# A change to a kernel

A Trainium2 kernel in raw Bass. Each change is traced through the code before it is run; then its result is given, and at the end why.

## The inputs

From the reference program:

~~~python
D_MODEL = 1024
BATCH = 1
SEQ = 512
DEPTH = 2
CHUNK = 64
N_META = 16
HEAD_DIM = 64
N_Q_HEADS = D_MODEL // HEAD_DIM
N_KV_HEADS = N_Q_HEADS // 4
GROUP = N_Q_HEADS // N_KV_HEADS
WINDOW = 128
WINDOW_CHUNKS = WINDOW // CHUNK
CONV_CH = D_MODEL
CONV_K = 31
D_FF = ((8 * D_MODEL // 3 + 127) // 128) * 128
Q_W = N_Q_HEADS * HEAD_DIM
KV_W = N_KV_HEADS * HEAD_DIM
P_IN = 2 * CONV_CH + Q_W + 2 * KV_W + 2 * D_MODEL
EPS = 1e-6
NEG = -1e30
kernel_name = "hybrid_conformer_swa_sink_meta"
_drawn_inputs = setup_inputs
def setup_inputs(seed: int = 0) -> dict:
    key = jax.random.key(seed)
    ks = jax.random.split(key, 24)
    nrm = lambda k, shape, s: jax.random.normal(k, shape, jnp.float32) * s
    gain = lambda k, shape: 1.0 + nrm(k, shape, 0.05)
    return {
        "x": nrm(ks[0], (BATCH, SEQ, D_MODEL), 1.0),
        "meta_tokens": nrm(ks[1], (N_META, D_MODEL), 1.0),
        "ffn1_norm": gain(ks[2], (DEPTH, D_MODEL)),
        "ffn1_w_in": nrm(ks[3], (DEPTH, D_MODEL, 2 * D_FF), D_MODEL ** -0.5),
        "ffn1_w_out": nrm(ks[4], (DEPTH, D_FF, D_MODEL), D_FF ** -0.5),
        "mix_norm": gain(ks[5], (DEPTH, D_MODEL)),
        "w_in": nrm(ks[6], (DEPTH, D_MODEL, P_IN), D_MODEL ** -0.5),
        "gate_bias": nrm(ks[7], (DEPTH, 2 * D_MODEL), 0.02),
        "conv_w": nrm(ks[8], (DEPTH, CONV_K, CONV_CH), CONV_K ** -0.5),
        "conv_b": nrm(ks[9], (DEPTH, CONV_CH), 0.02),
        "conv_ln_g": gain(ks[10], (DEPTH, CONV_CH)),
        "conv_ln_b": nrm(ks[11], (DEPTH, CONV_CH), 0.02),
        "conv_w_out": nrm(ks[12], (DEPTH, CONV_CH, D_MODEL), CONV_CH ** -0.5),
        "q_norm": gain(ks[13], (DEPTH, HEAD_DIM)),
        "k_norm": gain(ks[14], (DEPTH, HEAD_DIM)),
        "attn_sinks": nrm(ks[15], (DEPTH, N_Q_HEADS), 0.5),
        "attn_w_out": nrm(ks[16], (DEPTH, Q_W, D_MODEL), Q_W ** -0.5),
        "w_out": nrm(ks[17], (DEPTH, D_MODEL, D_MODEL), D_MODEL ** -0.5),
        "ffn2_norm": gain(ks[18], (DEPTH, D_MODEL)),
        "ffn2_w_in": nrm(ks[19], (DEPTH, D_MODEL, 2 * D_FF), D_MODEL ** -0.5),
        "ffn2_w_out": nrm(ks[20], (DEPTH, D_FF, D_MODEL), D_FF ** -0.5),
    }
def setup_inputs(seed=0):
    import zlib
    import numpy as np
    out = dict(_drawn_inputs(seed))
    spreads = {}
    factors = {'gate_bias': 8.0,
     'conv_b': 3.191,
     'conv_ln_b': 6.589,
     'q_norm': 8.0,
     'k_norm': 8.0,
     'attn_sinks': 8.0}
    for name, (base, spread) in spreads.items():
        noise = np.random.default_rng([zlib.crc32(name.encode()), seed]).standard_normal(out[name].shape)
        drawn = base * np.exp(spread * noise) if base else spread * noise
        out[name] = __import__('jax').numpy.asarray(drawn.astype(out[name].dtype))
    for name, factor in factors.items():
        out[name] = (out[name] * factor).astype(out[name].dtype)
    return out
~~~

## The kernel

This version passes the check below. Parts that the changes do not touch are left out, as marked.

~~~python
from contextlib import ExitStack
import concourse.bass as bass
from concourse import mybir
F32, F32R = mybir.dt.float32, mybir.dt.float32r
ACT = mybir.ActivationFunctionType
ALU = mybir.AluOpType
AX = mybir.AxisListType
P = 128
DEPTH, D, SEQ, META = 2, 1024, 512, 16
CHUNK, HD, CONV_K = 64, 64, 31
FF = 2816
NT = META + SEQ
NH = NT // 2
LAST = DEPTH - 1
KD, KF = D // P, FF // P
CHUNKS = ((0, 7), (7, 14), (14, KF))
STAGES = 2 * DEPTH
KP = KD // 2
# ... lines 19 to 21 left out
PAD = CHUNK - META
# ... lines 23 to 33 left out
A, B, GA, GB = "a", "b", "ga", "gb"
# ... lines 35 to 53 left out
U_A, U_S12, U_S43, U_A22 = (0, 8), (2, 10), (4, 12), (6, 7)
BASE_UNITS, MORE_UNITS = 8, 6
T1, T3, T2, T4, B21, B22, B11 = range(7)
PRODUCT = {"P1": (U_A, 0, B11), "P2": (U_A, 1, B21), "P3": (U_S43, 0, B22), "P4": (U_A22, 0, T4),
# ... lines 58 to 78 left out
ORDER = tap_order()
# ... lines 80 to 107 left out
REGION = regions()
def tensor_order():
    for s in range(STAGES):
        for c, (a, b) in enumerate(CHUNKS):
            for j in range(s * KF + a, s * KF + b):
                yield "P1", j
# ... lines 114 to 129 left out
def freed(j, part):
    s, c, i = chunk_of(j)
    product = {"A": "P2", "S12": "P6", "S43": "P7", "A22": "P4"}[part]
# ... lines 133 to 137 left out
    if after_mixer:
        m = {"A": 6, "S12": 7, "S43": 5, "A22": 4}[part]
        return USED["mix", s // 2, B_MO + m] if i or part == "A22" else 0
    if i == 0:
        return USED[product, j - 1]
    if part == "A22":
        return USED[product, j - 3]
    s, c, _ = chunk_of(j - 2)
    return USED["out", s, c, {"A": 6, "S12": 7, "S43": 5}[part]]
# ... lines 147 to 150 left out
def mix_freed(l, n):
# ... lines 152 to 155 left out
    if REGION[(2 * l + 1) * KF - 1] == 0:
        return USED[("P7", "P2", "P6")[n - 1], (2 * l + 1) * KF - 1]
    return USED["out", 2 * l, len(CHUNKS) - 1, n + 4]
def block_source(n):
# ... lines 160 to 168 left out
    return "w_in", (({A: 0, B: O_B, GA: O_GA, GB: O_GB}[kind] + j * P, P),)
def build(nc, x, params, qk_gain, sinks, pairs, outs7, outs8, mixes, out):
    rows = lambda w: w.rearrange("l (k p) n -> p l k n", p=P)
    ctx = ExitStack()
    with ctx:
        def sb(name, shape, dt=F32, at=ctx):
            return at.enter_context(nc.sbuf_tensor(name, shape, dt))
        def sem(name):
            return ctx.enter_context(nc.semaphore(name))
        resid = sb("resid", [P, KD, NT])
        shared = ExitStack()
        x7h, x7l = sb("x7h", [P, KP, 7 * NH], F32R, shared), sb("x7l", [P, KP, 7 * NH], F32R, shared)
# ... lines 181 to 184 left out
        wha = sb("wha", [P, BASE_UNITS, KP, P], F32R)
        whole = ExitStack()
        wfa = sb("wfa", [P, BASE_UNITS, KP, P], at=whole)
        whole.close()
        wla = sb("wla", [P, BASE_UNITS, KP, P], F32R)
# ... lines 190 to 192 left out
        ident, ones = sb("ident", [P, P]), sb("ones", [P, P])
# ... lines 194 to 208 left out
        whb = sb("whb", [P, MORE_UNITS, KP, P], F32R, ffn)
        whole = ExitStack()
        wfb = sb("wfb", [P, MORE_UNITS, KP, P], at=whole)
        whole.close()
        wlb = sb("wlb", [P, MORE_UNITS, KP, P], F32R, ffn)
        raw = sb("raw", [P, 2, 4 * KP, P], at=ffn)
# ... lines 215 to 226 left out
        sb("spare", [P, (MORE_UNITS * 2 * KP * P + 8 * KP * P) - (KD * NT + U_SLOTS * (CONV_K - 1 + NT)
                         + 2 * (PAD + NT) + 2 * NT + NCH * HD + 4 * P)], at=mix)
        gates_at = ExitStack()
        ga, gb = sb("ga", [P, KD, NT], at=gates_at), sb("gb", [P, KD, NT], at=gates_at)
# ... lines 231 to 234 left out
        acc_m, sq_m = pflat[:, 0:NT], pflat[:, NT:3 * NT].rearrange("p (s n) -> p s n", s=2)
        qsq = pflat[:, 0:2 * NT].rearrange("p (n j) -> p n j", j=2)
        po = ctx.enter_context(nc.psum_tensor("po", [P, 4, 512], F32))
        pstat = ctx.enter_context(nc.psum_tensor("pstat", [P, 2, 512], F32))
# ... lines 239 to 241 left out
        def score(i, h):
            return pstat[:, h, i * WK:(i + 1) * WK]
        scr = pstat[:, :, 0:SB * WK].rearrange("p h (i k) -> p h i k", k=WK)
        def s_win(i, h):
            a = i * WK + h * META
            return pstat[:, h, a:a + WIN]
        def s_meta(i, h):
            a = i * WK + (1 - h) * WIN
            return pstat[:, h, a:a + META]
        def drops(l, which):
            return l == LAST and which == 2
# ... lines 253 to 262 left out
        def pieces(post):
            return [(0, META, SEQ)] if post else [(h, h * NH, NH) for h in range(2)]
        def half(post):
            return SEQ // 2 if post else NH
        def units(bufs, u, n):
            t, u = (bufs[0], u) if u < BASE_UNITS else (bufs[1], u - BASE_UNITS)
            return t[:, u:u + n, :, :].rearrange("p u k c -> p (u k) c")
        hi_units, lo_units, f32_units = (wha, whb), (wla, wlb), (wfa, wfb)
# ... lines 271 to 281 left out
        def scratch(j):
            w = of_pair(j)[1]
            return tmp[:, 0:2 * w], tmp[:, 2 * w:4 * w], tmp[:, 4 * w:6 * w], tmp[:, 6 * w:7 * w], tmp[:, 7 * w:8 * w]
        def x7_scratch(s, kp):
# ... lines 286 to 291 stand in the diff
            last = s * KF + CHUNKS[c][1] - 1
            return (s * len(CHUNKS) + c) * KD + m + 1, OUT_UNITS[1 - REGION[last]][m % 3], CHUNKS[c][1] - CHUNKS[c][0]
        def out_load(s, c, m):
            return (s * len(CHUNKS) + c) * (3 if m % 3 < 2 else 2) + m // 3 + 1
        def mix_units(bufs, n):
            return units(bufs, MIX_UNITS[n % 4], 2)
# ... lines 298 to 301 left out
        def two(ap):
            return ap.rearrange("p (h n) -> p h n", h=2)
        def two1(ap):
            return ap.rearrange("p k (h n) -> p (k h) n", h=2)
# ... lines 306 to 312 stand in the diff
        ob_in, ob_hi, ob_lo = [sem(f"ob_in{s}") for s in range(3)], sem("ob_hi"), sem("ob_lo")
        b_done, t_step, x7_hi, x7_lo = sem("b_done"), sem("t_step"), sem("x7_hi"), sem("x7_lo")
        e1_done, e5_done, e6_done = sem("e1_done"), sem("e5_done"), sem("e6_done")
        c11_taken, c12_taken = sem("c11_taken"), sem("c12_taken")
# ... lines 317 to 321 left out
        x_in = [sem(f"x_in{k}") for k in range(KD)]
# ... lines 323 to 325 left out
        x_hi, x_sq, x_lo = sem("x_hi"), sem("x_sq"), sem("x_lo")
        acc_done = sem("acc_done")
        stat_ready, std_ready, rms_ready = sem("stat_ready"), sem("std_ready"), sem("rms_ready")
# ... lines 329 to 345 left out
        ln_std, ln_r, ln_y, ln_silu, ln_hi, ln_lo = (
            sem(f"ln_{n}") for n in ("std", "r", "y", "silu", "hi", "lo"))
# ... lines 348 to 352 left out
        def norm(l, which):
            return l * 3 + which
# ... lines 355 to 365 left out
        def _(sp):
            def load_x(k):
                sp.dma_start(resid[:, k, :], x[:, k, :]).then_inc(x_in[k], 16)
            def load_pair(j):
                j0, j1 = run_of(j)
# ... lines 371 to 378 stand in the diff
                sp.dma_start(raw[:, j % 2, 0:KP, :], pairs[j, :, 0:KP, :]).then_inc(raw22_in[j % 2], 16)
            def load_out(s, c, m):
                count, u, k = out_block(s, c, m)
                sp.wait_ge(blk_used, out_freed(s, c, m))
# ... lines 383 to 385 left out
                sp.dma_start(units(f32_units, u, 2)[:, 0:k, :], src).then_inc(ob_in[m % 3], 16)
# ... lines 387 to 405 left out
            for l in range(DEPTH):
                stage(2 * l)
                for g in range(GROUPS):
                    sp.wait_ge(kn_ready, l * GROUPS + g + 1)
                    sp.dma_start(kn[HD:P, PAD:], kn[0:HD, PAD:]).then_inc(kn_dup, 16)
                sp.wait_ge(blk_used, USED["mix", l, B_CONV])
# ... lines 412 to 414 left out
            for m in range(KD):
                sp.wait_ge(res_done, (STAGES * len(CHUNKS) - 1) * KD + m + 1)
                sp.dma_start(out[:, m, :], resid[:, m, META:]).then_inc(fin_out, 16)
            sp.wait_ge(fin_out, 16 * KD)
        @block.gpsimd
        def _(pool):
            nc.gpsimd.memset(eps64[:, :], HD * EPS).then_inc(const_done, 1)
            nc.gpsimd.memset(ident[:, :], 0.0).then_inc(const_done, 1)
            nc.gpsimd.memset(ones[:, :], 1.0).then_inc(const_done, 1)
            nc.gpsimd.memset(eps1[:, :], EPS).then_inc(const_done, 1)
            pool.wait_ge(const_done, 4)
# ... lines 426 to 432 stand in the diff
                pool.wait_ge(a22_neg, j)
                pool.dma_start(units(lo_units, U_A22[REGION[j]], 1), pairs[j, :, 0:KP, :], accum_op=ALU.add)\
                    .then_inc(a22_lo[j % 2], 16)
            def mix_hi(l, n):
                pool.wait_ge(blk_used, mix_freed(l, n))
                pool.dma_start(mix_units(hi_units, n), mixes[l * NBLK + n, :, :, :]).then_inc(w_hi[n % 4], 16)
            def mix_lo(l, n):
                pool.wait_ge(w_neg, l * NBLK + n + 1)
                pool.dma_start(mix_units(lo_units, n), mixes[l * NBLK + n, :, :, :], accum_op=ALU.add)\
                    .then_inc(w_lo[n % 4], 16)
            def stage(s):
                for c, (ta, tb) in enumerate(CHUNKS):
                    j0, j1 = s * KF + ta, s * KF + tb
                    more = j1 < run_of(j0)[1]
                    for j in range(j0, j1):
                        if j + 2 < j1:
                            base_lo(j + 2)
                        if j + 1 < j1:
                            base22_lo(j + 1)
                    if more:
# ... lines 453 to 477 stand in the diff
                mix_lo(l, 0)
                mix_hi(l, 1)
                for n in range(2, NBLK):
                    mix_hi(l, n)
                    mix_lo(l, n - 1)
                    if n == B_MO + 5:
                        base_lo((2 * l + 1) * KF)
                mix_lo(l, NBLK - 1)
                base22_lo((2 * l + 1) * KF)
                base_lo((2 * l + 1) * KF + 1)
                stage(2 * l + 1)
        @block.scalar
        def _(act):
            func = nc.scalar.activation
            act.dma_start(prm[:, :, :], params).then_inc(prm_in, 16)
            act.dma_start(qk[:, :], qk_gain).then_inc(par_in, 16)
            act.dma_start(sink[:, :, :, :], sinks).then_inc(par_in, 16)
            def neg(l, n):
# ... lines 496 to 499 left out
                func(mix_units(lo_units, n), mix_units(hi_units, n).bitcast(F32), ACT.Copy, scale=-1.0)\
                    .then_inc(w_neg, 1)
            def base_hi(j):
                act.wait_ge(raw_in[j % 2], 16 * (j // 2 + 1))
                if freed(j, "A"):
# ... lines 505 to 511 stand in the diff
            def base22_hi(j):
                act.wait_ge(raw22_in[j % 2], 16 * (j // 2 + 1))
                if freed(j, "A22"):
                    act.wait_ge(blk_used, freed(j, "A22"))
                hi = units(hi_units, U_A22[REGION[j]], 1)
                func(hi, raw[:, j % 2, 0:KP, :], ACT.Copy).then_inc(a22_hi, 1)
                if j == 0:
                    return
                act.wait_ge(a22_hi, j + 1)
                func(units(lo_units, U_A22[REGION[j]], 1), hi.bitcast(F32), ACT.Copy, scale=-1.0)\
                    .then_inc(a22_neg, 1)
            def sum_hi(j, part):
                act.wait_ge(s_sum, 4 * j + 2 * part + 2)
                u = (U_S12, U_S43)[part][REGION[j]]
                func(units(hi_units, u, 2), units(f32_units, u, 2), ACT.Copy).then_inc(s_hi, 1)
            def out_hi(s, c, m):
# ... lines 528 to 531 left out
                func(units(hi_units, u, 2)[:, 0:k, :], units(f32_units, u, 2)[:, 0:k, :], ACT.Copy).then_inc(ob_hi, 1)
            def copy_e1(j):
                act.wait_ge(blk_used, USED["P1", j])
                act.wait_ge(c12_taken, j)
                func(scratch(j)[4], x_bank(j), ACT.Copy).then_inc(e1_done, 1)
            def copy_e5(j):
                act.wait_ge(blk_used, USED["P5", j])
                act.wait_ge(c22_taken, j)
                func(scratch(j)[3], z_bank(j), ACT.Copy).then_inc(e5_done, 1)
            def copy_e6(j):
                act.wait_ge(blk_used, USED["P6", j])
                act.wait_ge(c11_taken, j + 1)
                func(scratch(j)[4], x_bank(j), ACT.Copy).then_inc(e6_done, 1)
            def silu(j):
                act.wait_ge(gate_done, 2 * j + 2)
                act.wait_ge(h_done, j)
                func(scratch(j)[1], scratch(j)[0], ACT.Silu).then_inc(silu_done, 1)
            def inner_hi(j):
                act.wait_ge(h_done, j + 1)
                a, w = of_pair(j)
                func(hh[:, chunk_of(j)[2], a:a + 2 * w], scratch(j)[2], ACT.Copy, scale=-1.0).then_inc(h_hi, 1)
            def x7_parts(l, which, s, m, gain):
                n = norm(l, which)
                a, w = of_pair(s * KF)
# ... lines 556 to 562 stand in the diff
                     scale=gain).then_inc(b_done, 1)
# ... lines 564 to 576 stand in the diff
            def gain_of(row, m):
                if row is None:
# ... lines 579 to 585 stand in the diff
            def outer(l, m, which, row):
                lw, ww = (l, which) if which < 3 else (l + 1, 0)
                if lw == DEPTH:
                    return
# ... lines 590 to 594 left out
            def ffn(l, f):
                s = 2 * l + f
                last_chunk = len(CHUNKS) - 1
                for c, (ta, tb) in enumerate(CHUNKS):
                    j0, j1 = s * KF + ta, s * KF + tb
                    more = j1 < run_of(j0)[1]
# ... lines 601 to 617 stand in the diff
                            sum_hi(j + 1, 0)
                        copy_e1(j)
                        if j + 2 < j1:
                            base_hi(j + 2)
                        elif j + 1 == j1:
                            out_hi(s, c, 0)
                            if more:
                                base_hi(j1)
                        copy_e5(j)
                        if j + 1 < j1:
                            sum_hi(j + 1, 1)
                        else:
                            out_hi(s, c, 1)
                        copy_e6(j)
                        if j + 1 < j1:
                            base22_hi(j + 1)
                        inner_hi(j - 1)
                    out_hi(s, c, 2)
                    silu(j1 - 1)
                    inner_hi(j1 - 1)
                    if more:
                        sum_hi(j1, 0)
                        base22_hi(j1)
                        sum_hi(j1, 1)
                    for m in range(KD):
                        if m:
                            out_hi(s, c, m + 2)
                        if m == KD - 1 and more:
                            base_hi(j1 + 1)
# ... lines 647 to 654 left out
            func(negm[:, 0, 0:1], eps1[:, :], ACT.Copy).then_inc(pt_ready, 1)
            act.wait_ge(prm_in, 16)
            for m in range(KD):
                act.wait_ge(x_in[m], 16)
# ... lines 659 to 667 stand in the diff
                if b == 0 and i < lead(l):
                    return
                if i == (lead(l) if b == 0 else 0):
                    act.wait_ge(m_ready, (l * GROUPS + g) * NBAT + b + 1)
# ... lines 672 to 694 left out
            def head_std(l, g):
                act.wait_ge(qk_stat, l * GROUPS + g + 1)
                func(qstd[:, lead(l):, :], qss[:, lead(l):, :], ACT.Sqrt, bias=eps64[:, :]).then_inc(qstd_ready, 1)
                func(two(t0[0:HD, :]), pstat[0:HD, :, 0:NH], ACT.Sqrt, bias=eps1[0:HD, :],
# ... lines 699 to 702 left out
            def fill_tanh(l, g, i):
                kind, j = FILL[g][i - 3]
                if kind == A:
# ... lines 706 to 709 left out
                else:
                    buf, row = (ga, R_GA) if kind == GA else (gb, R_GB)
# ... lines 712 to 714 left out
            def square_q(l, g, j):
                act.wait_ge(out_taken, tile(l, T_MIX) + g * GB_N + j + 3)
                a = first(l == LAST)
                func(qsq[:, a:, j], qb[:, a:, j], ACT.Square).then_inc(qsq_ready, 1)
            for l in range(DEPTH):
                ffn(l, 0)
                for g in range(GROUPS):
# ... lines 722 to 740 left out
                    func(t0[0:HD, :], kvp[0:HD, PAD:], ACT.Square).then_inc(ksq_ready, 1)
# ... lines 742 to 784 left out
                for k in range(KD):
                    act.wait_ge(ln_d, l * KD + k + 1)
                    act.wait_ge(ln_acc, l * LN_SUMS + KD - 1 + max(k - 1, 0))
                    func(sq_m[:, k % 2, a:], cv[:, k, a:], ACT.Square).then_inc(ln_sq, 1)
# ... lines 789 to 792 left out
                func(cols(t0[:, :], post), bank(pstat, post), ACT.Sqrt, bias=eps1[:, :], scale=1.0 / D)\
# ... lines 794 to 809 left out
                for m in range(KD):
                    neg(l, B_MO + 3 + m)
                    if m == 1:
                        base_hi(j0)
                    if m == 2:
                        sum_hi(j0, 0)
                    if m == 3:
                        sum_hi(j0, 1)
                    if m == 5:
                        base22_hi(j0)
                    if m == 7:
                        base_hi(j0 + 1)
# ... lines 822 to 825 left out
        def _(pe):
            mm, tr = nc.tensor.matmul, nc.tensor.transpose
            def products(l, n, out_slot, kt, mh_, ml_, begin=True, last=True, before=None, mid=None,
                         k0=0, done=True, post=False):
                s, turn = mix_turn(l, n)
                wh, wl = mix_units(hi_units, n), mix_units(lo_units, n)
                pe.wait_ge(w_lo[s], turn * 16)
                for k in range(k0, kt):
                    if before:
                        before(k)
                    if mid and k == (kt - 2 if before else kt // 2):
                        mid()
                    for p, (w, v) in enumerate(((wh, mh_), (wh, ml_), (wl, mh_))):
                        for h, t, width in pieces(post):
                            ins = mm(po[:, 2 * out_slot + h, 0:width], w[:, k, :],
                                     v[:, k, t:t + width],
                                     start=begin and k == 0 and p == 0,
                                     stop=last and k == kt - 1 and p == 2, skip_group_check=True)
                if done:
                    ins.then_inc(blk_used, 1)
            def seventh(name, j, bank, begin=True, ks=range(KP), before=None):
                part, at, operand = PRODUCT[name]
                u, w = part[REGION[j]] + at, of_pair(j)[1]
                hi, lo = units(hi_units, u, 1), units(lo_units, u, 1)
                cols7 = slice(operand * w, (operand + 1) * w)
                for kp in ks:
                    if before:
                        before(kp)
                    for p, (a, b) in enumerate(((hi, x7h), (hi, x7l), (lo, x7h))):
                        ins = mm(bank, a[:, kp, :], b[:, kp, cols7], start=begin and kp == 0 and p == 0,
                                 stop=kp == KP - 1 and p == 2, skip_group_check=True)
                if KP - 1 in ks:
                    ins.then_inc(blk_used, 1)
            def free(l, t):
# ... lines 860 to 869 stand in the diff
                pe.wait_ge(s_lo, 2 * j + 2)
                pe.wait_ge(e6_done, j + 1)
                pe.wait_ge(c12_taken, j + 1)
                seventh("P7", j, x_bank(j), begin=False)
            def last_product(j):
                pe.wait_ge(*((a22_lo[j % 2], 16 * ((j + 1) // 2)) if j else (first_lo, 2)))
                pe.wait_ge(c22_taken, j + 1)
                seventh("P4", j, x_bank(j), begin=False)
            def out_products(s, c, m, ks):
                count, u, n = out_block(s, c, m)
                hi, lo = units(hi_units, u, 2), units(lo_units, u, 2)
                j0 = s * KF + CHUNKS[c][0]
                post = s == STAGES - 1
                for k in ks:
                    if m == 0 and k >= n - 2:
                        pe.wait_ge(h_lo, j0 + k + 1)
                    for p, (a, b) in enumerate(((hi, hh), (hi, hl), (lo, hh))):
                        for h, t, width in pieces(post):
                            ins = mm(po[:, 2 * ps(m) + h, 0:width], a[:, k, :], b[:, k, t:t + width],
                                     start=k == 0 and p == 0, stop=k == n - 1 and p == 2, skip_group_check=True)
                if n - 1 in ks:
                    ins.then_inc(blk_used, 1)
            def ffn(l, f):
                s, which = 2 * l + f, 2 * f
                for c, (ta, tb) in enumerate(CHUNKS):
# ... lines 895 to 901 left out
                    for j in range(j0, j1):
                        X, Y, Z = x_bank(j), y_bank(j), z_bank(j)
                        opening = j == s * KF
                        if j == j0:
# ... lines 906 to 916 stand in the diff
                            pe.wait_ge(s_lo, 2 * j + 1)
                            bank_free(7)
                            if j:
# ... lines 920 to 929 stand in the diff
                            seventh("P2", j, Y)
                            if j == j0:
                                bank_free(7)
                                pe.wait_ge(c12_taken, j)
# ... lines 934 to 936 left out
                            seventh("P5", j, Z)
                        pe.wait_ge(e1_done, j + 1)
                        seventh("P6", j, X, begin=False)
# ... lines 940 to 943 left out
                        seventh("P3", j, Z, begin=False)
# ... lines 945 to 961 left out
            mm(ptr[:, 0:1], ident[:, :], ones[:, 0:1], start=True, stop=True).then_inc(pv_done, 1)
            def head_stats(l, g):
# ... lines 964 to 966 left out
                for pos in range(lead(l), NPOS):
                    mm(qss[:, pos, :], qsq[:, tok0(pos):tok0(pos) + CHUNK, :].rearrange("p n j -> p (n j)"),
                       halves[:, :], start=True, stop=True)
                for h in range(2):
                    mm(pstat[0:HD, h, 0:NH], ones[0:HD, 0:HD], t0[0:HD, h * NH:(h + 1) * NH],
# ... lines 972 to 977 left out
            def scores(l, g, b):
# ... lines 979 to 983 left out
                for i in range(lead(l) if b == 0 else 0, SB):
# ... lines 985 to 987 left out
                    if pos:
                        c = (pos - 1) * CHUNK
                        for h, r in enumerate(rows_of):
                            mm(s_win(i, h), q[r, :], kn[r, c:c + WIN], start=True, stop=True)
                    for h, r in enumerate(rows_of):
                        ins = mm(s_meta(i, h), q[r, :], kn[r, PAD:PAD + META], start=True, stop=True)
                ins.then_inc(s_ready, 1)
# ... lines 995 to 1008 left out
            def mix_values(l, g, pos):
# ... lines 1010 to 1019 left out
                if pos:
                    for h in range(2):
                        mm(dst[h * HD:(h + 1) * HD], vw[:, pos - 1, :], cut(pt[:, h, :]), start=True,
                           stop=False, skip_group_check=True)
                mm(dst, vm[:, :], cut(ptm[:, :]), start=pos == 0, stop=True,
                   skip_group_check=True).then_inc(pv_done, 1)
            def mixer_in(l):
                for g in range(GROUPS):
# ... lines 1028 to 1030 left out
                    before = g - 1
# ... lines 1032 to 1038 left out
                    if g:
                        mids[0] = do(lambda: V(6, before), lambda: T(7, before))
                        ends[0] = do(lambda: V(7, before), lambda: T(8, before))
                        mids[1] = do(lambda: V(8, before))
                    else:
                        mids[0] = do(lambda: stat(l, 1))
                    for i in range(GB_N):
# ... lines 1046 to 1049 left out
                        products(l, B_MIX + n, ps(n), KD, xh, xl, mid=mids.get(i),
                                 before=x_tile(l, 1) if n == 0 else None, post=short(l, g, i))
# ... lines 1052 to 1067 left out
            for l in range(DEPTH):
# ... lines 1069 to 1072 left out
                def ln_sum(count, done):
                    pe.wait_ge(ln_acc, l * LN_SUMS + count)
                    for h, t, width in pieces(post):
                        ins = mm(pstat[:, h, 0:width], ones[:, :], acc_m[:, t:t + width],
                                 start=True, stop=True)
                    ins.then_inc(done, 1)
# ... lines 1079 to 1083 left out
                for m in range(KD):
                    free(l, T_CONV + m)
                    products(l, B_CONV + m, ps(m), KD, xh, xl, post=post,
                             before=(lambda k: pe.wait_ge(ln_lo, l * KD + k + 1)) if m == 0 else None)
                for m in range(KD):
                    free(l, T_MO + m)
                    products(l, B_MO + m, ps(m), KD, mh, ml, post=post,
                             before=(lambda k: pe.wait_ge(mg_lo, l * KD + k + 1)) if m == 0 else None)
                ffn(l, 1)
        @block.vector
        def _(dve):
            tt, ts, stt = nc.vector.tensor_tensor, nc.vector.tensor_scalar, nc.vector.scalar_tensor_tensor
            flat = lambda ap: ap.rearrange("p k n -> p (k n)")
            def at(ap, m, t=0):
                return flat(ap[:, bass.ds(m, 1), t:])
            for h in range(2):
# ... lines 1100 to 1106 stand in the diff
                n = norm(l, which)
                dve.wait_ge(x_hi, l * KD + m + 1)
                stt(xl[:, m, :], resid[:, m, :], gain, xh[:, m, :].bitcast(F32), ALU.mult, ALU.subtract)\
                    .then_inc(x_lo, 1)
# ... lines 1111 to 1117 stand in the diff
                a, w = of_pair(s * KF)
                kp, odd = divmod(m, 2)
                scr7 = x7_scratch(s, kp)
                part = lambda i, o=1: scr7[:, i * w:(i + o) * w]
                b12 = part(7)
                k = s * KP + kp
                dve.wait_ge(b_done, s * KD + m + 1)
                if not odd:
                    tt(part(T1), part(B11), b12, ALU.subtract).then_inc(t_step, 1)
# ... lines 1127 to 1129 left out
                tt(part(T3), part(B22), b12, ALU.subtract).then_inc(t_step, 1)
                dve.wait_ge(t_step, 4 * k + 1)
                stt(part(T2), part(T1), -1.0, part(B22), ALU.mult, ALU.subtract).then_inc(t_step, 1)
                dve.wait_ge(t_step, 4 * k + 3)
                stt(part(T4), part(T2), -1.0, part(B21), ALU.mult, ALU.subtract).then_inc(t_step, 1)
                dve.wait_ge(x7_hi, 2 * k + 1)
                tt(x7l[:, kp, 4 * w:7 * w], part(B21, 3), x7h[:, kp, 4 * w:7 * w].bitcast(F32), ALU.subtract)\
                    .then_inc(x7_lo, 1)
                dve.wait_ge(x7_hi, 2 * k + 2)
                tt(x7l[:, kp, 0:4 * w], part(T1, 4), x7h[:, kp, 0:4 * w].bitcast(F32), ALU.subtract)\
# ... lines 1140 to 1142 left out
            def sum12(j):
                dve.wait_ge(raw_in[j % 2], 16 * (j // 2 + 1))
                dve.wait_ge(raw22_in[j % 2], 16 * (j // 2 + 1))
                tile4 = lambda i: raw[:, j % 2, i * KP:(i + 1) * KP, :]
                s12 = units(f32_units, U_S12[REGION[j]], 2)
                if freed(j, "S12"):
                    dve.wait_ge(blk_used, freed(j, "S12"))
                tt(s12[:, 0:KP, :], tile4(0), tile4(3), ALU.add).then_inc(s_sum, 1)
                dve.wait_ge(s_sum, 4 * j + 1)
                tt(s12[:, KP:, :], tile4(1), s12[:, 0:KP, :], ALU.add).then_inc(s_sum, 1)
            def sum43(j):
                tile4 = lambda i: raw[:, j % 2, i * KP:(i + 1) * KP, :]
                s12 = units(f32_units, U_S12[REGION[j]], 2)
                s43 = units(f32_units, U_S43[REGION[j]], 2)
# ... lines 1157 to 1159 left out
                tt(s43[:, 0:KP, :], tile4(2), s12[:, KP:, :], ALU.add).then_inc(s_sum, 1)
                tt(s43[:, KP:, :], tile4(1), tile4(3), ALU.add).then_inc(s_sum, 1)
            def sum_lo(j, part):
                dve.wait_ge(s_hi, 2 * j + part + 1)
                if part == 0:
                    dve.wait_ge(s_sum, 4 * j + 3)
                u = (U_S12, U_S43)[part][REGION[j]]
                tt(units(lo_units, u, 2), units(f32_units, u, 2), units(hi_units, u, 2).bitcast(F32), ALU.subtract)\
                    .then_inc(s_lo, 1)
            def out_lo(s, c, m):
                if m >= KD:
                    return
                count, u, k = out_block(s, c, m)
# ... lines 1173 to 1186 stand in the diff
                if l == 0:
                    dve.wait_ge(prm_in, 16)
                    dve.wait_ge(par_in, 32)
                    tt(gkq[:, :], qk[:, 0:DEPTH], qk[:, DEPTH:], ALU.mult).then_inc(gkq_done, 1)
# ... lines 1191 to 1203 left out
                ts(lsink[:, :, :], lsink[:, :, :], -1.0, None, ALU.mult)
                ts(lp[:, :, R_GA:R_GB + 1], lp[:, :, R_GA:R_GB + 1], 0.5, None, ALU.mult).then_inc(lay, 1)
# ... lines 1206 to 1208 left out
            def rms_of(l, which):
                dve.wait_ge(std_ready, norm(l, which) + 1)
                t = first(drops(l, which))
                nc.vector.reciprocal(rms[:, t:], t0[:, t:]).then_inc(rms_ready, 1)
            def gate_sum(j, h):
                w = of_pair(j)[1]
                g, copy = scratch(j)[0][:, h * w:(h + 1) * w], scratch(j)[4]
                if h == 0:
# ... lines 1217 to 1221 left out
                    tt(g, y_bank(j), copy, ALU.add).then_inc(c11_taken, 1)
                else:
                    dve.wait_ge(blk_used, USED["P3", j])
                    dve.wait_ge(e6_done, j + 1)
                    tt(g, z_bank(j), copy, ALU.add).then_inc(c12_taken, 1)
            def gate_norm(j, h):
# ... lines 1228 to 1230 left out
                tt(g, g, rms[:, a + h * w:a + (h + 1) * w], ALU.mult).then_inc(gate_done, 1)
            def up2(j):
# ... lines 1233 to 1237 left out
                tt(scratch(j)[2][:, w:], x_bank(j), scratch(j)[3], ALU.add).then_inc(c22_taken, 1)
            def inner(j):
                w = of_pair(j)[1]
                _, silu, h, _, _ = scratch(j)
                dve.wait_ge(blk_used, USED["P4", j])
                dve.wait_ge(silu_done, j + 1)
                tt(h[:, 0:w], x_bank(j), silu[:, 0:w], ALU.mult).then_inc(c21_taken, 1)
                dve.wait_ge(c22_taken, j + 1)
                tt(h[:, w:], h[:, w:], silu[:, w:], ALU.mult).then_inc(h_done, 1)
            def inner_lo(j):
# ... lines 1248 to 1250 left out
                stt(hl[:, i, a:a + 2 * w], scratch(j)[2], -1.0, hh[:, i, a:a + 2 * w].bitcast(F32), ALU.mult,
                    ALU.subtract).then_inc(h_lo, 1)
            def ffn(l, f):
                s = 2 * l + f
                post = s == STAGES - 1
                for c, (ta, tb) in enumerate(CHUNKS):
                    j0, j1 = s * KF + ta, s * KF + tb
                    more = j1 < run_of(j0)[1]
                    for j in range(j0, j1):
                        if j == s * KF:
# ... lines 1261 to 1266 left out
                            dve.wait_ge(rms_ready, norm(l, 2 * f) + 1)
# ... lines 1268 to 1270 left out
                            continue
# ... lines 1272 to 1301 left out
                    if last and lw < DEPTH:
                        nc.vector.memset(acc_m, 0.0).then_inc(acc_done, 2)
                    for m in range(KD):
# ... lines 1305 to 1316 left out
                        stt(cols(t0[:, :], post), slot(ps(m), post), 0.5, cols(rms[:, :], post), ALU.mult, ALU.mult)\
# ... lines 1318 to 1320 left out
                        tt(resid[:, m, a:], resid[:, m, a:], t0[:, a:], ALU.add).then_inc(res_done, 1)
# ... lines 1322 to 1325 left out
            def mixer_out(l):
                j0 = (2 * l + 1) * KF
                post = l == LAST
                nc.vector.memset(acc_m, 0.0).then_inc(acc_done, 2)
                for m in range(KD):
# ... lines 1331 to 1336 left out
                    stt(cols(resid[:, m, :], post), slot(ps(m), post), 0.5, cols(resid[:, m, :], post), ALU.mult,
                        ALU.add).then_inc(out_taken, 1)
                    x7_operands(l, 2, 2 * l + 1, m)
            def taps(l, begin, last):
                a = first(l == LAST)
                for j, k in ORDER[begin:last]:
                    u = ub[:, j % U_SLOTS, k + a:k + NT]
                    w = lp[:, j, R_CW + k:R_CW + k + 1]
                    if k == 0:
                        dve.wait_ge(u_ready, l * KD + j + 1)
                        ts(cv[:, j, a:], u, w, lp[:, j, R_CB:R_CB + 1], ALU.mult, ALU.add).then_inc(conv_step, 1)
                    else:
                        dve.wait_ge(conv_step, l * KD * CONV_K + STEP_OF[j, k - 1])
                        stt(cv[:, j, a:], u, w, cv[:, j, a:], ALU.mult, ALU.add).then_inc(conv_step, 1)
            def take(l, g, i):
# ... lines 1352 to 1357 left out
                else:
                    kind, j = FILL[g][i - 3]
                    if kind == A:
                        if j >= U_SLOTS:
                            dve.wait_ge(conv_step, l * KD * CONV_K + STEP_OF[j - U_SLOTS, CONV_K - 1])
                        stt(two(ub[:, j % U_SLOTS, CONV_K - 1:]), slot(ps(n)), 0.5, two(rms[:, :]),
                            ALU.mult, ALU.mult).then_inc(out_taken, 1)
                        return
                    dst = t1[:, :] if kind == B else (ga if kind == GA else gb)[:, j, :]
                post = short(l, g, i)
                tt(cols(dst, post), slot(ps(n), post), cols(rms[:, :], post), ALU.mult).then_inc(out_taken, 1)
            def glu(l, g, i):
# ... lines 1370 to 1374 left out
                stt(u, t1[:, :], 1.0, u, ALU.add, ALU.mult).then_inc(u_ready, 1)
                return 1
            def head_rms(l, g):
# ... lines 1378 to 1382 left out
                ts(nqrms[:, :, :], qrms[:, :, :], -1.0, None, ALU.mult)
# ... lines 1384 to 1388 left out
            def row_max(l, g, b):
# ... lines 1390 to 1404 left out
                tt(negm[:, :, :], negm[:, :, :], ns, ALU.min).then_inc(neg_step, 1)
                dve.wait_ge(neg_step, n + 1)
                tt(sdif[:, :, :], negm[:, :, :], ns, ALU.subtract).then_inc(m_ready, 1)
            def norm_p(l, g, b):
                n = (l * GROUPS + g) * NBAT + b
                dve.wait_ge(exp_done, n + 1)
                tt(rden[:, :, :], psum[:, :, :], sexp[:, :, :], ALU.add).then_inc(den_step, 1)
# ... lines 1412 to 1419 left out
            def o_lo_part(l, g, b):
# ... lines 1421 to 1424 left out
                tt(al[:, js, a:z], src, ah[:, js, a:z].bitcast(F32), ALU.subtract).then_inc(o_lo, 1)
            for l in range(DEPTH):
# ... lines 1427 to 1432 left out
                dve.wait_ge(rms_ready, norm(l, 1) + 1)
# ... lines 1434 to 1468 left out
                late = len(ORDER) - tap
# ... lines 1470 to 1485 left out
                for k in range(KD + 1):
                    if k < KD:
                        stt(cols(cv[:, k, :], post), bank(pstat, post), -1.0 / D, cols(cv[:, k, :], post), ALU.mult,
                            ALU.add).then_inc(ln_d, 1)
                    if k:
                        dve.wait_ge(ln_sq, l * KD + k)
                        if k == 1:
                            nc.vector.tensor_copy(acc_m[:, a:], sq_m[:, 0, a:]).then_inc(ln_acc, 1)
                        else:
                            dve.wait_ge(ln_acc, n + KD - 1 + k - 1)
                            tt(acc_m[:, a:], acc_m[:, a:], sq_m[:, (k - 1) % 2, a:], ALU.add).then_inc(ln_acc, 1)
# ... lines 1497 to 1503 left out
                for k in range(KD + 1):
                    if k < KD:
                        tt(cv[:, k, a:], cv[:, k, a:], rms[:, a:], ALU.mult).then_inc(ln_y, 1)
# ... lines 1507 to 1514 left out
                for m in range(KD):
# ... lines 1516 to 1521 left out
                    tt(t1[:, a:], t1[:, a:], gb[:, m, a:], ALU.add).then_inc(mg_sum, 1)
                    dve.wait_ge(mg_hi, l * KD + m + 1)
                    tt(ml[:, m, a:], t1[:, a:], mh[:, m, a:].bitcast(F32), ALU.subtract).then_inc(mg_lo, 1)
# ... lines 1525 to 1570 left out
~~~

## The check

Each version is built for the chip and then run in the instruction-level simulator with its race detector on. The run must end, and the outputs must be finite and agree with the reference within bounds. A version can fail by a data race, a semaphore race, a deadlock, NaN or inf, wrong values, a read of memory that it has not written, or a refusal by the build. The simulator fills memory that was never written with NaN and refuses most reads of bytes that still belong to an earlier tile.

## Change 1, to the kernel above

~~~diff
--- before.py
+++ after.py
@@ -286,6 +286,8 @@
             if s == 0 and kp % 2:
                 return ga[:, 0:KP, :].rearrange("p k n -> p (k n)")
             return tmp[:, :]
+        def first_sq(m):
+            return ga[:, KP + m % 4, :]
         def ps(n):
             return (n + 1) % 2
         def out_block(s, c, m):
@@ -306,7 +308,7 @@
         w_hi, w_neg = [sem(f"w_hi{s}") for s in range(4)], sem("w_neg")
         w_lo = [sem(f"w_lo{s}") for s in range(4)]
         raw_in, raw22_in = [sem(f"raw_in{s}") for s in range(2)], [sem(f"raw22_in{s}") for s in range(2)]
-        prm_in, first_lo = sem("prm_in"), sem("first_lo")
+        prm_in, first_lo, sq_used = sem("prm_in"), sem("first_lo"), sem("sq_used")
         a_hi, a_neg, a_lo = sem("a_hi"), sem("a_neg"), [sem(f"a_lo{s}") for s in range(2)]
         a22_hi, a22_neg, a22_lo = sem("a22_hi"), sem("a22_neg"), [sem(f"a22_lo{s}") for s in range(2)]
         s_sum, s_hi, s_lo = sem("s_sum"), sem("s_hi"), sem("s_lo")
@@ -371,8 +373,8 @@
                 if j - 2 >= j0:
                     sp.wait_ge(a_hi, j - 1)
                     sp.wait_ge(s_sum, 4 * (j - 1))
-                if j == 2:
-                    sp.wait_ge(first_lo, 2)
+                if j in (2, 3):
+                    sp.wait_ge(first_lo, j)
                 sp.dma_start(raw[:, j % 2, KP:4 * KP, :], pairs[j, :, KP:4 * KP, :]).then_inc(raw_in[j % 2], 16)
                 if j - 2 >= j0:
                     sp.wait_ge(a22_hi, j - 1)
@@ -426,7 +428,7 @@
             nc.gpsimd.affine_select(out=ident[:, :], in_=ident[:, :], compare_op=ALU.not_equal, fill=1.0,
                                     base=0, pattern=[[-1, P]], channel_multiplier=1).then_inc(const_done, 1)
             def base_lo(j):
-                pool.wait_ge(a_neg, j)
+                pool.wait_ge(a_neg, j - 1)
                 pool.dma_start(units(lo_units, U_A[REGION[j]], 2), pairs[j, :, KP:3 * KP, :], accum_op=ALU.add)\
                     .then_inc(a_lo[j % 2], 16)
             def base22_lo(j):
@@ -453,25 +455,6 @@
                         base_lo(j1)
                         base22_lo(j1)
                         base_lo(j1 + 1)
-            def squares(m):
-                pool.wait_ge(x_in[m], 16)
-                pool.wait_ge(acc_done, m + 1)
-                nc.gpsimd.tensor_tensor(sq_m[:, m % 2, :], resid[:, m, :], resid[:, m, :], ALU.mult).then_inc(x_sq, 1)
-                pool.wait_ge(x_sq, m + 1)
-                pool.wait_ge(acc_done, m + 2)
-                nc.gpsimd.tensor_tensor(acc_m, acc_m, sq_m[:, m % 2, :], ALU.add).then_inc(acc_done, 1)
-            pool.wait_ge(a_hi, 1)
-            nc.gpsimd.tensor_tensor(units(lo_units, U_A[REGION[0]], 2), raw[:, 0, KP:3 * KP, :],
-                                    units(hi_units, U_A[REGION[0]], 2).bitcast(F32), ALU.subtract)\
-                .then_inc(first_lo, 1)
-            for m in range(KD):
-                squares(m)
-                if m == 3:
-                    base_lo(1)
-            pool.wait_ge(a22_hi, 1)
-            nc.gpsimd.tensor_tensor(units(lo_units, U_A22[REGION[0]], 1), raw[:, 0, 0:KP, :],
-                                    units(hi_units, U_A22[REGION[0]], 1).bitcast(F32), ALU.subtract)\
-                .then_inc(first_lo, 1)
             for l in range(DEPTH):
                 stage(2 * l)
                 mix_hi(l, 0)
@@ -505,7 +488,7 @@
                     act.wait_ge(blk_used, freed(j, "A"))
                 hi = units(hi_units, U_A[REGION[j]], 2)
                 func(hi, raw[:, j % 2, KP:3 * KP, :], ACT.Copy).then_inc(a_hi, 1)
-                if j == 0:
+                if j < 2:
                     return
                 act.wait_ge(a_hi, j + 1)
                 func(units(lo_units, U_A[REGION[j]], 2), hi.bitcast(F32), ACT.Copy, scale=-1.0).then_inc(a_neg, 1)
@@ -556,7 +539,7 @@
                 kp, odd = divmod(m, 2)
                 tmp = x7_scratch(s, kp)
                 if s:
-                    act.wait_ge(acc_done, n * (KD + 2) + m + 1)
+                    act.wait_ge(acc_done, n * (KD + 2) + m + 1 - KD)
                 if m > (1 if s else 3):
                     act.wait_ge(x7_lo, (s * KP + kp - (s == 0)) * 2)
                 func(tmp[:, 4 * w:6 * w] if odd else tmp[:, 6 * w:8 * w], resid[:, m, a:], ACT.Identity,
@@ -564,13 +547,14 @@
                 if odd:
                     act.wait_ge(b_done, s * KD + m + 1)
                     func(x7h[:, kp, 4 * w:7 * w], tmp[:, 4 * w:7 * w], ACT.Copy).then_inc(x7_hi, 1)
-                if s:
-                    func(sq_m[:, m % 2, a:], resid[:, m, a:], ACT.Square).then_inc(x_sq, 1)
+                if s == 0 and m > 3:
+                    act.wait_ge(sq_used, m - 3)
+                func(sq_m[:, m % 2, a:] if s else first_sq(m), resid[:, m, a:], ACT.Square).then_inc(x_sq, 1)
                 if odd:
                     act.wait_ge(t_step, (s * KP + kp + 1) * 4)
                     func(x7h[:, kp, 0:4 * w], tmp[:, 0:4 * w], ACT.Copy).then_inc(x7_hi, 1)
             def x_parts(l, which, m, s, gain):
-                act.wait_ge(acc_done, norm(l, which) * (KD + 2) + m + 1)
+                act.wait_ge(acc_done, norm(l, which) * (KD + 2) + m + 1 - KD)
                 xm = resid[:, m, :]
                 func(xh[:, m, :], xm, ACT.Identity, scale=gain).then_inc(x_hi, 1)
                 func(sq_m[:, s, :], xm, ACT.Square).then_inc(x_sq, 1)
@@ -579,7 +563,7 @@
                     return gnext[:, bass.ds(m, 1)]
                 return lp[:, bass.ds(m, 1), row:row + 1].rearrange("p a b -> p (a b)")
             def std(l, which):
-                act.wait_ge(stat_ready, norm(l, which) + 1)
+                act.wait_ge(*((stat_ready, norm(l, which)) if norm(l, which) else (sq_used, KD)))
                 post = drops(l, which)
                 func(cols(t0[:, :], post), bank(pstat, post), ACT.Sqrt, bias=eps1[:, :], scale=1.0 / D)\
                     .then_inc(std_ready, 1)
@@ -601,17 +585,28 @@
                     for j in range(j0, j1):
                         if j == j0:
                             copy_e1(j)
-                            if j > s * KF:
-                                sum_hi(j + 1, 0)
                             copy_e5(j)
                             if j == s * KF:
                                 std(l, 2 * f)
-                            copy_e6(j)
-                            if j == s * KF:
+                                copy_e6(j)
                                 sum_hi(j + 1, 0)
+                            else:
+                                sum_hi(j + 1, 0)
+                                copy_e6(j)
                             sum_hi(j + 1, 1)
                             base_hi(j + 2)
                             base22_hi(j + 1)
+                            continue
+                        if j == s * KF + 1:
+                            copy_e1(j)
+                            sum_hi(j + 1, 0)
+                            copy_e5(j)
+                            silu(j - 1)
+                            sum_hi(j + 1, 1)
+                            copy_e6(j)
+                            base_hi(j + 2)
+                            base22_hi(j + 1)
+                            inner_hi(j - 1)
                             continue
                         silu(j - 1)
                         if j + 1 < j1:
@@ -659,9 +654,10 @@
                 x7_parts(0, 0, 0, m, prm[:, m, R_FFN1 * DEPTH:R_FFN1 * DEPTH + 1])
                 if m == 1:
                     base_hi(0)
+                if m == 3:
+                    base22_hi(0)
                 if m == 5:
                     sum_hi(0, 0)
-            base22_hi(0)
             sum_hi(0, 1)
             base_hi(1)
             def attn_exp(l, g, b, i):
@@ -860,10 +856,16 @@
                 pe.wait_ge(out_taken, tile(l, t) + 1)
             def stat(l, which):
                 acc = acc_m
-                pe.wait_ge(acc_done, (norm(l, which) + 1) * (KD + 2))
+                pe.wait_ge(acc_done, (norm(l, which) + 1) * (KD + 2) - KD)
                 for h, t, width in pieces(drops(l, which)):
                     ins = mm(pstat[:, h, 0:width], ones[:, :], acc[:, t:t + width], start=True, stop=True)
                 ins.then_inc(stat_ready, 1)
+            def first_stat(m):
+                pe.wait_ge(x_sq, m + 1)
+                for h, t, width in pieces(False):
+                    ins = mm(pstat[:, h, 0:width], ones[:, :], first_sq(m)[:, t:t + width], start=m == 0,
+                             stop=m == KD - 1, skip_group_check=True)
+                ins.then_inc(sq_used, 1)
             def x_tile(l, which):
                 return lambda k: pe.wait_ge(x_lo, l * KD + k + 1)
             def late_products(j):
@@ -906,11 +908,16 @@
                             bank_free(6)
                         if j > 2:
                             pe.wait_ge(c21_taken, j - 2)
-                        pe.wait_ge(*((a_lo[j % 2], 16 * ((j + 1) // 2)) if j else (first_lo, 1)))
+                        pe.wait_ge(*((a_lo[j % 2], 16 * (j // 2)) if j > 1 else (first_lo, 2 * j + 1)))
                         if opening:
                             x7 = lambda part: lambda kp: pe.wait_ge(x7_lo, (s * KP + kp) * 2 + part)
                             early = range(KP - 1)
-                            seventh("P1", j, X, ks=early, before=x7(1))
+                            def tile_pair(kp):
+                                if s == 0:
+                                    first_stat(2 * kp)
+                                    first_stat(2 * kp + 1)
+                                x7(1)(kp)
+                            seventh("P1", j, X, ks=early, before=tile_pair)
                             if j:
                                 pe.wait_ge(c11_taken, j)
                             seventh("P2", j, Y, ks=early, before=x7(1))
@@ -920,10 +927,11 @@
                                 pe.wait_ge(c12_taken, j)
                             seventh("P5", j, Z, ks=early, before=x7(2))
                             late = range(KP - 1, KP)
-                            seventh("P1", j, X, ks=late, before=x7(1))
+                            seventh("P1", j, X, ks=late, before=tile_pair)
                             seventh("P2", j, Y, ks=late, before=x7(1))
                             seventh("P5", j, Z, ks=late, before=x7(2))
-                            stat(l, which)
+                            if s:
+                                stat(l, which)
                         else:
                             seventh("P1", j, X)
                             pe.wait_ge(c11_taken, j)
@@ -1100,7 +1108,6 @@
                 for half in range(2):
                     nc.vector.memset(halves[h * HD:(h + 1) * HD, half:half + 1], float(h == half))\
                         .then_inc(halves_done, 1)
-            nc.vector.memset(acc_m, 0.0).then_inc(acc_done, 2)
             nc.vector.memset(sdif[:, :, :], 0.0).then_inc(out_taken, 2)
             nc.vector.memset(smax[:, :, :], 0.0).then_inc(o_lo, 1)
             def x_lo_part(l, which, m, s, gain):
@@ -1111,7 +1118,7 @@
                 add_squares(n, m, 0)
             def add_squares(n, m, t):
                 dve.wait_ge(x_sq, n * KD + m + 1)
-                dve.wait_ge(acc_done, n * (KD + 2) + m + 2)
+                dve.wait_ge(acc_done, n * (KD + 2) + m + 2 - KD)
                 tt(acc_m[:, t:], acc_m[:, t:], sq_m[:, m % 2, t:], ALU.add).then_inc(acc_done, 1)
             def x7_operands(l, which, s, m):
                 n = norm(l, which)
@@ -1173,14 +1180,24 @@
                 dve.wait_ge(ob_hi, count)
                 tt(units(lo_units, u, 2)[:, 0:k, :], units(f32_units, u, 2)[:, 0:k, :],
                    units(hi_units, u, 2)[:, 0:k, :].bitcast(F32), ALU.subtract).then_inc(ob_lo, 1)
+            def first_base_lo(part, j):
+                a, z, first_unit, n = (KP, 3 * KP, U_A, 2) if part == "A" else (0, KP, U_A22, 1)
+                dve.wait_ge(a_hi if part == "A" else a22_hi, j + 1)
+                u = first_unit[REGION[j]]
+                tt(units(lo_units, u, n), raw[:, j, a:z, :], units(hi_units, u, n).bitcast(F32), ALU.subtract)\
+                    .then_inc(first_lo, 1)
             for k in range(KD):
                 x7_operands(0, 0, 0, k)
+                if k == 1:
+                    first_base_lo("A", 0)
                 if k == 3:
                     sum12(0)
                     sum43(0)
                 if k == 5:
                     sum_lo(0, 0)
             sum_lo(0, 1)
+            first_base_lo("A22", 0)
+            first_base_lo("A", 1)
             def layer_params(l):
                 dve.wait_ge(x_sq, norm(l, 0) * KD + KD)
                 dve.wait_ge(x7_lo, (2 * l + 1) * KD)
~~~

### Trace

1. The hunks, in order.
- New `first_sq(m)` = `ga[:, KP + m % 4, :]`, slots 4 to 7 of `ga`.
- New semaphore `sq_used`.
- `load_pair`: for j 2 and 3, a wait on `first_lo` >= j.
- `base_lo`: the `a_neg` threshold falls from j to j-1.
- Pool: `squares` and the two `first_lo` subtractions are removed, with the `base_lo(1)` call.
- ACT `base_hi`: no negation for j < 2.
- ACT `x7_parts` and `x_parts`: `acc_done` thresholds less KD. Squares for s = 0 go to `first_sq`, with a `sq_used` wait.
- `std`: waits on `stat_ready` >= n, or on `sq_used` >= 8 for norm 0.
- ACT `ffn`: new order for the stage's first two j. `base22_hi(0)` moves to m == 3.
- PE `stat`: threshold less KD. `first_stat` accumulates into `pstat`. `a_lo` and `first_lo` thresholds change, and `tile_pair` is added.
- DVE: the initial `memset(acc_m, 0.0).then_inc(acc_done, 2)` is removed, the `add_squares` threshold is lowered by KD, and `first_base_lo` is added.

2. Does `first_sq` collide with the x7 scratch? For s = 0 and odd kp the scratch is `ga[:, 0:KP, :]`, 4*528 = 2112 columns = 8*264, so it is slots 0 to 3. The squares use slots 4 to 7, which are disjoint. Slot 4 is rewritten at m = 4 after `act.wait_ge(sq_used, 1)`, which `first_stat(0)` raises after its read. At m = 7 the wait is 4, raised by `first_stat(3)`. Reuse is ordered by `act.wait_ge(sq_used, m - 3)`.

3. Are the new matmuls legal and correctly accumulated? `ones` and `first_sq` are both F32 in SBUF, N = 264, and each half h has its own 2 KiB bank of `pstat`. `start=m == 0` clears each bank once and m = 1..7 add. The PSUM page of the Trainium skill says that a `first_mm` clears only its own bank and written quadrants, so a start in the other half's bank does no harm. The old `stat` wrote `pstat` while X, Y and Z of the opening products were live, so those live sums are in other banks. `std(0, 0)` reads after `sq_used` >= 8, which is after the last matmul.

4. Can the opening deadlock? PE first waits `first_lo` >= 1. DVE raises it after k == 1, needing `a_hi` >= 1, and ACT does `base_hi(0)` after m == 1. PE at kp = 0 takes squares 0 and 1, then waits `x7_lo` 1. At kp = 1 it takes squares 2 and 3, freeing ACT for m = 6 (`sq_used` 3) and m = 7 (`sq_used` 4). At kp = 2 it needs squares 4 and 5, for which ACT needs `sq_used` 1 and 2 and `x7_lo` 2. P2 and P5 early need at most `x7_lo` 6, from DVE k = 5. Squares 6 and 7 precede late P1. ACT's m = 6 needs `x7_lo` 4, from DVE k = 3. DVE `sum_lo(0, 0)` needs `sum_hi(0, 0)`, issued after m = 5. No cycle is present here.

5. `first_lo` order on DVE: A of j = 0 gives 1, A22 of 0 gives 2, A of 1 gives 3. PE waits 2*j+1 = 1 for j = 0 and 3 for j = 1, and `last_product(0)` waits 2. SP's load of j = 2 over `raw[:, 0]` waits 2, and j = 3 over `raw[:, 1]` waits 3. All match. `first_base_lo("A", 1)` waits `a_hi` >= 2, from `base_hi(1)`, which has waited for the raw load.

6. `a_neg` and `a_lo`: the first negation is j = 2, giving `a_neg` 1. `base_lo(2)` waits 1 and `base_lo(3)` waits 2. `a_lo[0]` gets 16 from j = 2 and PE waits 16*(2//2) = 16. For j = 3, `a_lo[1]` gets 16 and PE waits 16. For j = 4 the wait is 32 after two DMAs. These agree.

7. `stat_ready`: `stat` no longer runs for norm 0, so norm n brings it to n, which `std` awaits. `x_sq`: ACT now raises 8 for norm 0 in place of Pool, so n*KD+m+1 in `add_squares` stays right.

8. `acc_done` in the old code: the initial memset gives 2, and Pool's eight adds give 10. Each later norm has a memset (+2) and eight `add_squares` (+8), so norm n starts at 10n. Old `add_squares` waits 10n+m+2, which is exactly memset plus m adds. Old `stat` waits 10(n+1), exactly the total. Could norm 0 have had other, unseen contributions? The old exact totals leave no room for any: an extra 2 would let `stat` run ahead of the last adds.

9. `acc_done` in the new code: the memset's 2 and Pool's 8 are both gone, so norm 0 contributes 0. Is the correction of KD = 8 enough? Ten were removed. Norm 1 (l = 0, which = 1) starts with `nc.vector.memset(acc_m, 0.0).then_inc(acc_done, 2)` in `ffn`'s last chunk, so the value is 2. ACT's `x_parts(0, 1, 0, ...)` waits `norm(l, which) * (KD + 2) + m + 1 - KD` = 10+0+1-8 = 3. The next increment is `add_squares(1, 0, ...)`, which waits first for `x_sq` >= 9, raised by that same `x_parts` after its wait, and then for `acc_done` >= 10+0+2-8 = 4. Nothing printed raises 2 to 3.

10. Could `add_squares` run for norm 0 and supply the missing counts? The tail of `x7_operands` is left out. It is unchanged, and in the old code eight extra adds there would have taken norm 0 to 18 and broken step 8's exact count. So it does not run for s = 0. The later norms carry the same shortage: before add m, the available value is 10(n-1)+2+m = 10n+m-8 against a wait of 10n+m-6. `stat` for norm 1 waits 20-8 = 12 where only 10 can be reached.

11. ACT's new order at j = s*KF+1 puts `silu(j-1)` after `sum_hi(j+1, 0)`. DVE's order of `inner(0)` and `sum12(2)` is in left-out lines, so this cannot be decided. Were it wrong it would also be a wait cycle. `inner_hi(0)` still waits `h_done` 1 after `silu(0)`.

12. Weighing: the opening, the slot reuse and the `first_lo` and `a_neg` counts hold up. The certain fault on every schedule is the `acc_done` renumbering. At the end of the first FFN, ACT waits for 3 with the semaphore at 2, DVE waits for ACT's square, and PE's mixer products wait for `x_lo`. No earlier race or wrong value appears in the printed lines. The forecast is a hang.

Verdict before the run: it deadlocks (chance of passing: 4 in 100).

### Result

The version deadlocked.

~~~text
DeadlockException: Deadlock detected!
simulate(): machine quiescent with 9 timeline(s) still parked — deadlock:
  Core 0: DVE waits for ACT, ACT waits for DVE.
  Core 0: DVE is stuck at I-25979 (TensorScalarPtr, kernel.py:1116): x_hi (Sem161) is 0 and must be >= 1. ACT I-2316 (Activation, kernel.py:559) would add 1, but ACT is stuck at it; 15 more instructions would add to it.
  Core 0: ACT is stuck at I-2316 (Activation, kernel.py:559): acc_done (Sem164) is 2 and must be >= 3. DVE I-25982 (TensorTensor, kernel.py:1122) would add 1, but comes 2 instructions after I-25979, where DVE is stuck; 43 more instructions would add to it.
  Core 0: SP is stuck at I-211 (DMACopy, kernel.py:388): blk_used (Sem147) is 175 and must be >= 176. PE I-8736 (Matmult, kernel.py:890) would add 1, but comes 48 instructions after I-8688, where PE is stuck; 674 more instructions would add to it.
  Core 0: PL is stuck at I-806 (DMACopy, kernel.py:443): w_neg (Sem104) is 0 and must be >= 1. ACT I-2345 (Activation, kernel.py:483) would add 1, but comes 19 instructions after I-2316, where ACT is stuck; 135 more instructions would add to it.
  Core 0: PE is stuck at I-8688 (EventSemaphore, just before kernel.py:890): ob_lo (Sem131) is 19 and must be >= 20. DVE I-25984 (TensorTensor, kernel.py:1181) would add 1, but comes 3 instructions after I-25979, where DVE is 
~~~

## Trying a fix

Steps 9 and 10 found it: the message has ACT parked in `x_parts` with `acc_done` 2 against 3, and DVE at `x_hi` 0 against 1. Norm 0 lost `KD + 2` counts, so all four waits, `x7_parts`, `add_squares` and `stat` included, must drop by that.

~~~diff
--- before.py
+++ after.py
@@ -540,5 +540,5 @@
                 tmp = x7_scratch(s, kp)
                 if s:
-                    act.wait_ge(acc_done, n * (KD + 2) + m + 1 - KD)
+                    act.wait_ge(acc_done, (n - 1) * (KD + 2) + m + 1)
                 if m > (1 if s else 3):
                     act.wait_ge(x7_lo, (s * KP + kp - (s == 0)) * 2)
@@ -555,5 +555,5 @@
                     func(x7h[:, kp, 0:4 * w], tmp[:, 0:4 * w], ACT.Copy).then_inc(x7_hi, 1)
             def x_parts(l, which, m, s, gain):
-                act.wait_ge(acc_done, norm(l, which) * (KD + 2) + m + 1 - KD)
+                act.wait_ge(acc_done, (norm(l, which) - 1) * (KD + 2) + m + 1)
                 xm = resid[:, m, :]
                 func(xh[:, m, :], xm, ACT.Identity, scale=gain).then_inc(x_hi, 1)
@@ -857,5 +857,5 @@
             def stat(l, which):
                 acc = acc_m
-                pe.wait_ge(acc_done, (norm(l, which) + 1) * (KD + 2) - KD)
+                pe.wait_ge(acc_done, norm(l, which) * (KD + 2))
                 for h, t, width in pieces(drops(l, which)):
                     ins = mm(pstat[:, h, 0:width], ones[:, :], acc[:, t:t + width], start=True, stop=True)
@@ -1119,5 +1119,5 @@
             def add_squares(n, m, t):
                 dve.wait_ge(x_sq, n * KD + m + 1)
-                dve.wait_ge(acc_done, n * (KD + 2) + m + 2 - KD)
+                dve.wait_ge(acc_done, (n - 1) * (KD + 2) + m + 2)
                 tt(acc_m[:, t:], acc_m[:, t:], sq_m[:, m % 2, t:], ALU.add).then_inc(acc_done, 1)
             def x7_operands(l, which, s, m):
~~~

Norm 1 now waits for 1 in ACT, 2 before the first add and 10 in `stat`; its memset and eight adds supply 2 to 10. Later norms repeat this ten higher, and no printed caller reaches these waits for norm 0. No memory access is added. The remaining risk is a fault past the first FFN, in the new ACT order of a later stage or in a left-out wait; the printed counts for `a_neg`, `a_lo` and `stat_ready` agree there. Chance of passing: 88 in 100.

The patched version passed the check.

The run confirms that the four renumbered waits clear the deadlock and that no later fault shows in the simulator; the patched version was not run on a chip. It is a cure: each wait again stands as far above the count at which its norm starts as it did before the change. It adds no order and gives up no part of the change. Only `x_parts` had been reached, so the other three hunks rest on the arithmetic, not on separate runs.

## Why change 1 failed

The rule that decides the case is that a wait above any count that can still be raised before it never passes; it comes from the code's arithmetic and the message. Before the change, norm 0 supplied the ten counts that norm 1's thresholds assumed. The change removed all ten and lowered the thresholds by only `KD`, which is eight. A chip would hang as well: the Trainium skill, on debugging hangs, names unsatisfiable semaphore waits as a cause.

The trace in hindsight. The forecast was right. Steps 8 to 10 decided it and hold.

Step 1 is false in "new order for the stage's first two j". The stage's first j keeps its order; what moves is j = s*KF+1 and the first j of the chunks at 7 and 14, where `sum_hi(j + 1, 0)` now follows `copy_e5`.

Step 12 is false in "DVE waits for ACT's square" (it is stuck earlier, at `x_hi` >= 1) and in "PE's mixer products wait for `x_lo`": PE is stuck at `ob_lo` 19, needing 20.

Step 3's bank separation and step 11 rested on left-out lines. The patched version keeps the new orders and `first_stat` and passes, which settles both for the simulator.

To carry over. When a change removes one round of work on a counting semaphore, add up every increment that leaves, the initial memset's included, and recompute the waits of all remaining rounds against that total.
